# A change to a kernel

A Trainium2 kernel in Tile. Each change is traced through the code before it is run; then its result is given, and at the end why.

## The inputs

From the reference program:

~~~python
D_MODEL = 2048
BATCH = 1
SEQ = 512
DEPTH = 2
GRID_W = 64
CTX_LEN = 256
HEAD_DIM = 128
Q_BLOCK = 128
ROPE_BASE = 10000.0
EPS = 1e-6
NEG_INF = -1e30
A_HEADS = 8
A_QK_DIM = 64
A_V_DIM = 128
B_HEADS = 8
B_KV_HEADS = 2
WINDOW = 128
NBAND = (WINDOW + Q_BLOCK - 1) // Q_BLOCK
PAD = NBAND * Q_BLOCK
BAND = (2 * NBAND + 1) * Q_BLOCK
C_HEADS = 8
C_KV_HEADS = 2
D_HEADS = 8
D_Q_RANK = 512
D_KV_RANK = 256
D_NOPE = 128
D_ROPE = 64
D_V = 128
A_Q = A_HEADS * 2 * A_QK_DIM
A_K = A_HEADS * 2 * A_QK_DIM
A_V = A_HEADS * A_V_DIM
A_IN = A_Q + A_K + A_V
B_Q = B_HEADS * HEAD_DIM
B_K = B_KV_HEADS * HEAD_DIM
B_V = B_KV_HEADS * HEAD_DIM
B_IN = B_Q + B_K + B_V
C_Q = C_HEADS * HEAD_DIM
C_K = C_KV_HEADS * HEAD_DIM
C_V = C_KV_HEADS * HEAD_DIM
C_IN = C_Q + C_K + C_V
D_IN = D_Q_RANK + D_KV_RANK + D_ROPE
MIX_WIDTH = A_HEADS * A_V_DIM + B_HEADS * HEAD_DIM
EVEN_IN = A_IN + B_IN + MIX_WIDTH
ODD_IN = C_IN + D_IN + MIX_WIDTH
N_EVEN = (DEPTH + 1) // 2
N_ODD = DEPTH // 2
def setup_inputs(seed: int = 0) -> dict:
    key = jax.random.key(seed)
    ks = jax.random.split(key, 23)
    n = lambda k, shape, s: jax.random.normal(k, shape, jnp.float32) * s
    gain = lambda k, shape: 1.0 + 0.02 * jax.random.normal(k, shape, jnp.float32)
    return {
        "x": n(ks[0], (BATCH, SEQ, D_MODEL), 1.0),
        "c": n(ks[1], (BATCH, D_MODEL), 1.0),
        "ctx": n(ks[2], (BATCH, CTX_LEN, D_MODEL), 1.0),
        "c_ctx": n(ks[3], (D_MODEL,), 1.0),
        "w_mod": n(ks[4], (DEPTH, D_MODEL, 3 * D_MODEL), 0.5 * D_MODEL ** -0.5),
        "b_mod": n(ks[5], (DEPTH, 3 * D_MODEL), 0.01),
        "norm_g": gain(ks[6], (DEPTH, D_MODEL)),
        "w_o": n(ks[7], (DEPTH, MIX_WIDTH, D_MODEL), MIX_WIDTH ** -0.5),
        "final_g": gain(ks[8], (D_MODEL,)),
        "e_w_in": n(ks[9], (N_EVEN, D_MODEL, EVEN_IN), D_MODEL ** -0.5),
        "a_lam_q1": n(ks[10], (N_EVEN, A_QK_DIM), 0.1),
        "a_lam_k1": n(ks[11], (N_EVEN, A_QK_DIM), 0.1),
        "a_lam_q2": n(ks[12], (N_EVEN, A_QK_DIM), 0.1),
        "a_lam_k2": n(ks[13], (N_EVEN, A_QK_DIM), 0.1),
        "a_sub_g": gain(ks[14], (N_EVEN, A_V_DIM)),
        "b_sink": n(ks[15], (N_EVEN, B_HEADS), 1.0),
        "o_w_in": n(ks[16], (N_ODD, D_MODEL, ODD_IN), D_MODEL ** -0.5),
        "c_q_g": gain(ks[17], (N_ODD, HEAD_DIM)),
        "c_k_g": gain(ks[18], (N_ODD, HEAD_DIM)),
        "d_q_a_g": gain(ks[19], (N_ODD, D_Q_RANK)),
        "d_kv_a_g": gain(ks[20], (N_ODD, D_KV_RANK)),
        "d_w_q_b": n(ks[21], (N_ODD, D_Q_RANK, D_HEADS * (D_NOPE + D_ROPE)), D_Q_RANK ** -0.5),
        "d_w_kv_b": n(ks[22], (N_ODD, D_KV_RANK, D_HEADS * (D_NOPE + D_V)), D_KV_RANK ** -0.5),
    }
def setup_inputs(seed=0):
    import zlib
    import numpy as np
    out = dict(_drawn_inputs(seed))
    spreads = {}
    factors = {'b_mod': 8.0,
     'norm_g': 8.0,
     'final_g': 23.87,
     'a_lam_q1': 8.0,
     'a_lam_k1': 3.508,
     'a_lam_q2': 200.0,
     'a_lam_k2': 3.92,
     'a_sub_g': 8.0,
     'b_sink': 8.0,
     'c_q_g': 8.0,
     'c_k_g': 8.0,
     'd_q_a_g': 8.0,
     'd_kv_a_g': 8.0,
     'd_w_q_b': 5.155}
    for name, (base, spread) in spreads.items():
        noise = np.random.default_rng([zlib.crc32(name.encode()), seed]).standard_normal(out[name].shape)
        drawn = base * np.exp(spread * noise) if base else spread * noise
        out[name] = __import__('jax').numpy.asarray(drawn.astype(out[name].dtype))
    for name, factor in factors.items():
        out[name] = (out[name] * factor).astype(out[name].dtype)
    return out
~~~

## The kernel

This version passes the check below. Parts that the changes do not touch are left out, as marked.

~~~python
# ... lines 1 to 3 stand in the diff
import concourse.tile as tile
from concourse import mybir
from concourse._compat import with_exitstack
F32 = mybir.dt.float32
F32R = mybir.dt.float32r
AF = mybir.ActivationFunctionType
ALU = mybir.AluOpType
AX = mybir.AxisListType
PSUM = bass.MemoryType.PSUM
DRAM = bass.MemoryType.DRAM
P = 128
D_MODEL = 2048
NCH = D_MODEL // P
SEQ = 512
CTX = 256
TOK = SEQ + CTX
EPS = 1e-6
NEG = -1e30
GRID_W = 64
A_Q0, A_K0, A_V0 = 0, 1024, 2048
B_Q0, B_K0, B_V0 = 3072, 4096, 4352
E_G0 = 4608
C_Q0, C_K0, C_V0 = 0, 1024, 1280
D_CQ0, D_CKV0, D_KPE0 = 1536, 2048, 2304
O_G0 = 2432
LAM_INIT = 0.2
V_C, V_CC, V_NG, V_SUB, V_CQ, V_CK, V_QA, V_KVA, V_FG = 0, 16, 32, 64, 65, 66, 67, 71, 73
NV1 = 89
@with_exitstack
def trunk_kernel(ctx: ExitStack, tc: tile.TileContext, T):
    nc = tc.nc
    out = T["out"]
    const = ctx.enter_context(tc.tile_pool(name="const", bufs=1))
    hp = ctx.enter_context(tc.tile_pool(name="hp", bufs=32))
    wp = ctx.enter_context(tc.tile_pool(name="wp", bufs=4))
    sm = ctx.enter_context(tc.tile_pool(name="sm", bufs=6))
    dr = ctx.enter_context(tc.tile_pool(name="dr", bufs=1, space=DRAM))
    psj = ctx.enter_context(tc.tile_pool(name="psj", bufs=3, space=PSUM))
    pss = ctx.enter_context(tc.tile_pool(name="pss", bufs=1, space=PSUM))
    pst = ctx.enter_context(tc.tile_pool(name="pst", bufs=2, space=PSUM))
    pso = ctx.enter_context(tc.tile_pool(name="pso", bufs=1, space=PSUM))
    att = ExitStack()
    sp = {}
    for nme, bufs in (("s3", 11), ("tm", 3), ("ep", 3), ("pp", 1)):
        sp[nme] = att.enter_context(tc.tile_pool(name=nme, bufs=bufs))
    def sbanks():
        return pss.tile([P, 1024], F32, tag="S", name="S")
    def slot(name):
        return sp["s3"].tile([P, TOK], F32, tag="s3", name=name)
    def slotr(name):
        return sp["s3"].tile([P, TOK], F32R, tag="s3", name=name)
    def oslot(name):
        return sp["s3"].tile([P, TOK], F32, tag="o", name=name, bufs=2)
    def sgslot(name):
        return sp["s3"].tile([P, TOK], F32, tag="sg", name=name, bufs=2)
    def tmp(name):
        return sp["tm"].tile([P, TOK], F32, tag="tmp", name=name)
    def hslot(name, dt=F32R):
        return hp.tile([P, TOK], dt, tag="hT", name=name)
    x1d = [dr.tile([P, SEQ], F32, name=f"x1d{j}") for j in range(NCH)]
    xad = [dr.tile([P, TOK], F32, name=f"xad{j}") for j in range(NCH)]
    yd = [[dr.tile([P, TOK], F32, name=f"yd{l}_{j}") for j in range(NCH)] for l in range(2)]
    sgd = [dr.tile([P, SEQ], F32, name=f"sgd{j}") for j in range(8)]
    vrow = sp["ep"].tile([P, TOK], F32, name="e")[:, 0:2 * P]
# ... lines 68 to 72 left out
    ident = identr.bitcast(F32)
# ... lines 74 to 77 left out
    tp = pst.tile([P, 512], F32, name="T")
    nc.tensor.transpose(out=tp[:, :NV1], in_=vrow[:NV1, 0:P], identity=ident[:NV1, :NV1])
    nc.vector.tensor_copy(vcol, tp[:, :NV1])
    tp = pst.tile([P, 512], F32, name="T")
# ... lines 82 to 96 left out
    def mod_finish(l, k0, nk, src, nv=2):
# ... lines 98 to 105 left out
    def mod_first(k):
        acc = pst.tile([P, 512], F32, name="T")
        for sec in range(2):
            at = 0
            while at < NCH:
                if sec == 0 and k < 14:
                    n = min(6, NCH - at)
                    raw = hslot("mraw0", F32)
                elif (at > 0) == (sec > 0):
                    n = 8
                    raw = wp.tile([P, 1024], F32, name="mraw", bufs=2)
                else:
                    n = 8
                    raw = sp["pp"].tile([P, 6, 256], F32, tag="ptl" if (k % 2 if k < 14 else sec) else "pth", name="mraw1")
                    raw = raw.rearrange("p a b -> p (a b)")
                rv = raw[:, :n * P].rearrange("p (k c) -> p k c", k=n)
                last_raw[0] = nc.sync.dma_start(raw[:, :n * P], T["wm0"][k, sec][:, at * P:(at + n) * P])
                for i in range(n):
                    j = (at + i) % 4
                    nc.tensor.matmul(acc[32 * j:32 * j + 32, P * sec:P * sec + P], lhsT=sil[:, at + i, :],
                                     rhs=rv[:, i, :], start=(at + i < 4), stop=(at + i >= NCH - 4),
                                     tile_position=(0, 32 * j))
                at += n
                if sec == 0 or at < NCH:
                    yield
        asb = sp["ep"].tile([P, TOK], F32, name="e")[:, 0:256]
        nc.scalar.copy(asb, acc[:, :256])
        mp = acc[:, 256:260].rearrange("p (s v) -> p s v", s=2)
        for sec in range(2):
            nc.tensor.matmul(mp[:, sec, :], lhsT=asb[:, P * sec:P * sec + P], rhs=sel, start=True, stop=True)
        for sec in range(2):
            mod_finish(0, k + NCH * (1 - sec), 1, mp[:, sec:sec + 1, :])
        yield
    def mod_later(l, b, nv, behind=None):
        macc = sm.tile([P, 2, 512], F32, name="macc", bufs=1)
        for r in range(8):
            raw = wp.tile([P, 1024], F32, name="mraw", bufs=2)
            rv = raw.rearrange("p (k c) -> p k c", k=2)
            with tc.issue_after(behind.ins) if behind is not None else nullcontext():
                nc.sync.dma_start(raw, T["wm1"][b + 4 if l else b - 8, r])
            for i in range(2):
                for v in range(nv):
                    sc = silc[:, 16 * v + 2 * r + i:16 * v + 2 * r + i + 1]
                    if r == 0 and i == 0:
                        nc.scalar.mul(macc[:, v, :], rv[:, i, :], sc)
                    elif v == 1:
                        nc.scalar.mul(rv[:, i, :], rv[:, i, :], sc)
                        nc.gpsimd.tensor_tensor(macc[:, v, :], macc[:, v, :], rv[:, i, :], op=ALU.add)
# ... lines 154 to 161 stand in the diff
                at = 4 * i + 2 * v
                nc.tensor.matmul(mp[:, at:at + 2], lhsT=macc[:, v, 128 * i:128 * i + 128],
                                 rhs=ones[:, 0:2], start=True, stop=True)
        mod_finish(l, 4 * b, 4, mp[:, 0:16].rearrange("p (a v o) -> p a v o", v=2, o=2)[:, :, 0:nv, 0], nv)
        yield
    def shift(l, k, v):
        return modc[l][:, k, v:v + 1]
    def ascale(l, k, v):
        return modc[l][:, NCH + k, v:v + 1]
    def gatec(l, k, v):
        return modc[l][:, 2 * NCH + k, v:v + 1]
    hT = []
    last_x = None
    def later():
        for b in range(8, 12):
            yield from mod_later(0, b, 2)
        for b in (4, 5, 6, 7, 0, 1, 2, 3):
            yield from mod_later(1, b, 2)
        for b in range(8, 12):
            yield from mod_later(1, b, 1, last_x)
# ... lines 182 to 188 stand in the diff
    def sub(o, a, h):
        nc.vector.tensor_tensor(o, a, h.bitcast(F32), op=ALU.subtract)
    def spread_to(dst, cols, ts):
        for i, t in enumerate(ts):
            nc.tensor.matmul(dst[:, P * i:P * i + P], lhsT=cols[:, 2 * t:2 * t + 1].broadcast_to([P, P]), rhs=ident,
                             start=True, stop=True)
    def spread(cols, dst):
        for ts in ((0, 1, 2, 3), (4, 5)):
            tp = psj.tile([P, 512], F32, name="J")
            spread_to(tp, cols, ts)
            nc.vector.tensor_copy(dst[:, P * ts[0]:P * ts[-1] + P], tp[:, :P * len(ts)])
    def jbank():
        return psj.tile([P, 512], F32, name="J")
    def tbank():
        return pst.tile([P, 512], F32, name="T")
    def rstd_cols(accs, ts, dim, name, bank=jbank):
        mp = bank()
        steps = [(a, t) for a in accs for t in ts]
        for i, (a, t) in enumerate(steps):
            nc.tensor.matmul(mp[:, 2 * t:2 * t + 2], lhsT=a[:, P * t:P * t + P], rhs=ones[:, 0:2],
                             start=(i == 0), stop=(i == len(steps) - 1))
        rs = sm.tile([P, 12], F32, name=name, bufs=2)
        n = 2 * len(ts)
        nc.scalar.activation(rs[:, :n], mp[:, :n], AF.Sqrt, bias=epsc, scale=1.0 / dim)
        nc.vector.reciprocal(rs[:, :n], rs[:, :n])
        return rs
    def wsplit(rv, nk):
        res = []
        for k0 in range(0, nk, 4):
            n = min(4, nk - k0)
            wh = wp.tile([P, 4, P], F32R, name="wh", bufs=4)
            wl = wp.tile([P, 4, P], F32R, name="wl", bufs=4)
            nc.scalar.copy(wh[:, :n, :], rv[:, k0:k0 + n, :])
            sub(wl[:, :n, :], rv[:, k0:k0 + n, :], wh[:, :n, :])
            res += [(wh[:, i, :], wl[:, i, :]) for i in range(n)]
        return res
    def wraw(w, col, k0, nk, raw=None):
        if raw is None:
            raw = wp.tile([P, 1024], F32, name="wraw", bufs=3)
        nc.sync.dma_start(raw[:, :nk * P], w[col // P][:, k0 * P:(k0 + nk) * P])
        return raw[:, :nk * P].rearrange("p (k c) -> p k c", k=nk)
    def mm_step(lat, cx, wk, xk, first, last, opens=True, closes=True, at=(0, 512)):
        wh, wl = wk
        xh, xl = xk
        regs = [(lat, *at)] + ([(cx, 512, 768)] if cx is not None else [])
        for o, c0, c1 in regs:
            nc.tensor.matmul(o, lhsT=wh, rhs=xh[:, c0:c1], start=first and (opens or o is lat), stop=False)
            nc.tensor.matmul(o, lhsT=wh, rhs=xl[:, c0:c1], start=False, stop=False)
        for o, c0, c1 in regs:
            nc.tensor.matmul(o, lhsT=wl, rhs=xh[:, c0:c1], start=False, stop=last and (closes or o is lat))
    def proj(w, col, xs=None, lat_only=False, at=(0, 512)):
        xs = hT if xs is None else xs
        n = len(xs)
        lat = psj.tile([P, 512], F32, name="J")[:, :at[1] - at[0]]
        cx = None if lat_only else psj.tile([P, 512], F32, name="J")[:, :256]
        for k0 in range(0, n, 8):
            nk = min(8, n - k0)
            ws = wsplit(wraw(w, col, k0, nk), nk)
            for i in range(nk):
                mm_step(lat, cx, ws[i], xs[k0 + i], k0 + i == 0, k0 + i == n - 1, at=at)
        return lat, cx
    xT = []
    ss = sp["ep"].tile([P, TOK], F32, name="e")
    for k in range(NCH):
# ... lines 253 to 255 left out
        sq = ss if k == 0 else sp["ep"].tile([P, TOK], F32, name="e")
# ... lines 257 to 260 left out
    rs0 = sp["ep"].tile([P, TOK], F32, name="e")
# ... lines 262 to 274 left out
    nlam = const.tile([P, 1], F32, name="nlam")
    nc.vector.scalar_tensor_tensor(nlam, lam2[:, 1:2], -LAM_INIT, lam2[:, 0:1], op0=ALU.add, op1=ALU.subtract)
    subc = const.tile([P, 1], F32, name="subc")
    nc.vector.tensor_scalar(subc, vcol[:, V_SUB:V_SUB + 1], 0.5 * (1.0 - LAM_INIT), None, op0=ALU.mult)
    cs = {}
    def load_cs(dim):
        for nme in ("cos", "sin"):
            t = const.tile([P, SEQ], F32, tag=nme, name=f"{nme}{dim}")
            nc.sync.dma_start(t, T[f"{nme}{dim}"])
            cs[nme] = t
# ... lines 285 to 288 left out
    halves = ((0, 0, 512), (1, 512, 768))
    def make_h(l, k, xk, rs, xn, first):
        (nc.gpsimd if k % 3 else nc.vector).tensor_tensor(xn, xk, rs, op=ALU.mult)
        h = hslot(f"h{l}_{k}")
        lo = hslot(f"l{l}_{k}")
        for v, c0, c1 in halves:
            a = ascale(l, k, v) if first == "norm" else 1.0
            nc.scalar.activation(h[:, c0:c1], xn[:, c0:c1], AF.Identity, bias=shift(l, k, v), scale=a)
        for v, c0, c1 in halves:
# ... lines 298 to 308 left out
    o_start = pso.tile([P, 512], F32, name="O")
    start_cols = (A_K0, A_Q0, A_V0, E_G0)
    start_ps = [(psj.tile([P, 512], F32, name="J") if i < 3 else o_start, s_start[:, 256 * i:256 * i + 256])
                for i in range(4)]
    hs = [None] * NCH
    ws4 = [None] * 4
    for k in range(2):
        for _ in mod_first(k):
# ... lines 317 to 320 left out
        for i, (lat, cx) in enumerate(start_ps):
            if k % 4 == 0:
                raw = sm.tile([P, 2, 512], F32, name="macc", bufs=1).rearrange("p a b -> p (a b)") if i == 3 else None
# ... lines 324 to 326 left out
        for _ in nxt:
# ... lines 328 to 330 left out
    xT = None
    hT.extend(hs)
    def rope(r, dim):
        cos, sin = cs["cos"], cs["sin"]
# ... lines 335 to 342 left out
        return sp["ep"].tile([P, TOK], F32, tag="e", name=name)
    def roped(pl, pc, dim, mk=tmp):
        r = mk("r")
        nc.scalar.copy(r[:, :512], pl)
        if pc is not None:
            nc.scalar.copy(r[:, 512:768], pc)
        rope(r, dim)
        return r
    def q_stacks(r, n, mk):
        qa, qb = mk("qa"), mk("qb")
        nc.scalar.copy(qa[0:64, :n], r[0:64, :n])
        nc.scalar.copy(qb[64:128, :n], r[64:128, :n])
        sub(qa[64:128, :n], r[0:64, :n], qa[0:64, :n])
        sub(qb[0:64, :n], r[64:128, :n], qb[64:128, :n])
        return qa, qb
    def k_stacks(r, mk):
        res = []
        for m in range(2):
            rows = slice(64 * m, 64 * m + 64)
            h, lo = mk("kh"), mk("kl")
            for o in (64 * m, 64 - 64 * m):
                nc.scalar.copy(h[o:o + 64, :], r[rows, :])
            for o in (64 * m, 64 - 64 * m):
                sub(lo[o:o + 64, :], r[rows, :], h[rows, :])
            res.append((h, lo))
        return res
    def split(r, n, mk, name):
        h, lo = mk(name + "h"), mk(name + "l")
        nc.scalar.copy(h[:, :n], r[:, :n])
        sub(lo[:, :n], r[:, :n], h[:, :n])
        return h, lo
    def v_tokens(pl, pc, mk, mke=tmp):
        ev = mke("ev")
        nc.scalar.copy(ev[:, :512], pl)
        nc.scalar.copy(ev[:, 512:768], pc)
        vh, vl = mk("vh"), mk("vl")
        for c0, c1 in ((0, 512), (512, 768)):
            tp = psj.tile([P, 512], F32, name="J")
            for c in range(c0, c1, 128):
                nc.tensor.transpose(out=tp[:, c - c0:c - c0 + 128], in_=ev[:, c:c + 128], identity=ident)
            nc.scalar.copy(vh[:, c0:c1], tp[:, :c1 - c0])
            sub(vl[:, c0:c1], tp[:, :c1 - c0], vh[:, c0:c1])
        return vh, vl
    def silu2(pl, pc, mk):
        sg = mk("sg")
        for ps, c0, c1 in ((pl, 0, 512), (pc, 512, 768)):
            if ps is None:
                continue
            th = tmp("th")
            nc.scalar.activation(th[:, :c1 - c0], ps, AF.Tanh, scale=0.5)
            nc.vector.scalar_tensor_tensor(sg[:, c0:c1], th[:, :c1 - c0], 1.0, ps, op0=ALU.add, op1=ALU.mult)
        return sg
    def scores(passes, lo, hi, masks=()):
        S = sbanks()
        n = len(passes)
        for i, (q, k) in enumerate(passes):
            nc.tensor.matmul(S[:, 256:512], lhsT=q, rhs=k[:, 512:768], start=(i == 0), stop=(i == n - 1))
        end = 512 + 128 * (hi - lo)
        if hi > lo:
            for i, (q, k) in enumerate(passes):
                nc.tensor.matmul(S[:, 512:end], lhsT=q, rhs=k[:, 128 * lo:128 * hi], start=(i == 0),
                                 stop=(i == n - 1 and not masks))
            for i, (blk, m) in enumerate(masks):
                at = 512 + 128 * (blk - lo)
                nc.tensor.matmul(S[:, at:at + 128], lhsT=identr, rhs=trir[:, 128 * m:128 * m + 128], start=False,
                                 stop=(i == len(masks) - 1))
        return S[:, 256:end]
    def softmax(S, scale, neg, sink=None):
        n = S.shape[-1]
        mc = sm.tile([P, 1], F32, name="mc")
        nc.vector.reduce_max(mc, S, axis=AX.X)
        nb = sm.tile([P, 1], F32, name="nb")
        if sink is not None:
            nc.vector.tensor_scalar(nb, mc, neg, nsink[:, sink:sink + 1], op0=ALU.mult, op1=ALU.min)
        else:
            nc.vector.tensor_scalar(nb, mc, neg, None, op0=ALU.mult)
        e = sp["ep"].tile([P, TOK], F32, name="e")[:, :n]
        r = sm.tile([P, 1], F32, name="rd")
        den = sm.tile([P, 1], F32, name="den")
        nc.scalar.activation(e, S, AF.Exp, bias=nb, scale=scale, accum_out=den)
        if sink is not None:
            es = sm.tile([P, 1], F32, name="es")
            nc.scalar.activation(es, sinkc[:, sink:sink + 1], AF.Exp, bias=nb)
            nc.vector.tensor_tensor(den, den, es, op=ALU.add)
        nc.vector.reciprocal(r, den)
        return e, r
    def p_tiles():
        return (sp["pp"].tile([P, 6, 256], F32R, name="pth"), sp["pp"].tile([P, 6, 256], F32R, name="ptl"))
    def p_pieces(nb):
        return [(0, nb)] if nb <= 2 else [(0, 2), (2, nb)]
    def p_transpose(e, pt, u):
        nb = e.shape[-1] // 128
        for b0, b1 in p_pieces(nb):
            tp = pst.tile([P, 512], F32, name="T")
            for b in range(b0, b1):
                nc.tensor.transpose(out=tp[:, 128 * (b - b0):128 * (b - b0) + 128],
                                    in_=e[:, 128 * b:128 * b + 128], identity=ident)
            tv = tp[:, :128 * (b1 - b0)].rearrange("p (b q) -> p b q", q=128)
            ph, pl = (t[:, b0:b1, 128 * u:128 * u + 128] for t in pt)
            nc.scalar.copy(ph, tv)
            sub(pl, tv, ph)
    def av(o, vh, vl, pt, blocks):
        cols = [slice(128 * kb, 128 * kb + 128) for kb in blocks]
        steps = []
        for b0, b1 in p_pieces(len(blocks)):
            for i in range(b0, b1):
                steps += [(vh, 0, i), (vl, 0, i)]
            steps += [(vh, 1, i) for i in range(b0, b1)]
        for n, (v, part, i) in enumerate(steps):
            nc.tensor.matmul(o, lhsT=v[:, cols[i]], rhs=pt[part][:, i, :], start=(n == 0), stop=(n == len(steps) - 1))
    def passes3(qh, ql, kh, kl, t):
# ... lines 454 to 550 stand in the diff
        return split(y, n, hslot, "y")
    ys = []
    acc1 = slot("acc")
    def out_chunk(j, pl, pc):
        res = slot("res")
        nc.sync.dma_start(res, T["xT"][j])
        nx = slot("nx")
        nc.vector.scalar_tensor_tensor(nx[:, :512], pl, gatec(0, j, 0), res[:, :512], op0=ALU.mult, op1=ALU.add)
        nc.vector.scalar_tensor_tensor(nx[:, 512:768], pc, gatec(0, j, 1), res[:, 512:768], op0=ALU.mult, op1=ALU.add)
        nc.sync.dma_start(x1d[j], nx[:, :512])
        if j == 0:
            sq = acc1
            nc.scalar.square(acc1, nx)
        else:
            sq = tmp("sq")
            nc.scalar.square(sq, nx)
        for v, c0, c1 in halves:
            nc.vector.tensor_scalar(nx[:, c0:c1], nx[:, c0:c1], ascale(1, j, v), None, op0=ALU.mult)
        nc.sync.dma_start(xad[j], nx)
        if 0 < j < NCH - 1:
            nc.gpsimd.tensor_tensor(acc1, acc1, sq, op=ALU.add)
        if j == NCH - 2:
            warm = sm.tile([P, 1], F32, name="warm", bufs=1)
# ... lines 574 to 592 stand in the diff
    s_start = sbanks()
    odd_cols = (C_K0, C_V0, C_Q0)
    odd_ps = [(psj.tile([P, 512], F32, name="J"), s_start[:, 256 * i:256 * i + 256] if i < 2 else None)
              for i in range(3)]
    for k in range(NCH):
        xk = slot("xk")
        last_x = nc.sync.dma_start(xk, xad[k])
        hT[k] = make_h(1, k, xk, rs1, tmp("xn"), "mod")
        for i, (lat, cx) in enumerate(odd_ps):
            if k % 4 == 0:
                ws4[i] = wsplit(wraw(w, odd_cols[i], k, 4), 4)
            mm_step(lat, cx, ws4[i][k % 4], hT[k], k == 0, k == NCH - 1, opens=(i % 2 == 0), closes=(i % 2 == 1))
    def both_signs(cols, f):
        v = cols[:, :8].rearrange("p (t s) -> p t s", s=2)
        for i, g in ((0, f), (1, -f)):
            nc.vector.tensor_scalar(v[:, :, i], v[:, :, i], g, None, op0=ALU.mult)
    def full_attend(kfn, vh, vl, scale_of, sg=None):
        O = pso.tile([P, 512], F32, name="O")
        for pi in range(2):
            pt = p_tiles()
            for u in range(2):
                t = 2 * pi + u
                e, rd = softmax(scores(kfn(t), 0, 4), *scale_of(t))
                nc.vector.tensor_scalar(e, e, rd, None, op0=ALU.mult)
                p_transpose(e, pt, u)
            av(O[:, 256 * pi:256 * pi + 256], vh, vl, pt, KEYS)
        o = oslot("oC")
        if sg is None:
            nc.scalar.mul(o[:, :512], O, 0.5)
        else:
            nc.vector.scalar_tensor_tensor(o[:, :512], O, 0.5, sg[:, :512], op0=ALU.mult, op1=ALU.mult)
        return o
    SC192 = float(192 ** -0.5)
    ckv, cq, dqs = [], [], []
    def d_lowrank():
        for i in range(2):
            pl, pc = proj(w, D_CKV0 + 128 * i)
            t = slot("ckv")
            nc.scalar.copy(t[:, :512], pl)
            nc.scalar.copy(t[:, 512:768], pc)
            ckv.append(t)
        acc = tmp("sq")
        nc.scalar.square(acc, ckv[0])
        sq = tmp("sq")
        nc.scalar.square(sq, ckv[1])
        cols = rstd_cols((acc, sq), range(6), 256, "rsx", tbank)
        for ts in ((0, 1, 2, 3), (4, 5)):
            mp = tbank()
            spread_to(mp, cols, ts)
            c0, c1 = P * ts[0], P * ts[-1] + P
# ... lines 643 to 646 left out
        for i in range(4):
            pl, _ = proj(w, D_CQ0 + 128 * i, lat_only=True)
# ... lines 649 to 652 left out
            else:
                sq = tmp("sq")
# ... lines 655 to 660 left out
    for g in range(2):
        pl, pc = proj(w, C_K0 + 128 * g) if g else odd_ps[0]
        sq = tmp("sq")
# ... lines 664 to 670 left out
        rs = rstd_cols((sq,), range(6), P, "rsx", bank)
        for ts in ((0, 1, 2, 3), (4, 5)):
            mp = bank()
            spread_to(mp, rs, ts)
            c0, c1 = P * ts[0], P * ts[-1] + P
            nc.vector.tensor_tensor(kn[:, c0:c1], kn[:, c0:c1], mp[:, :c1 - c0], op=ALU.mult)
        rope(kn, 128)
        kh, kl = split(kn, TOK, slotr, "k")
        vh, vl = v_tokens(*(proj(w, C_V0 + 128 * g) if g else odd_ps[1]), slotr)
        for hh in range(4):
# ... lines 681 to 683 left out
            pl, _ = proj(w, C_Q0 + 128 * h, lat_only=True) if h else odd_ps[2]
            sq = tmp("sq")
            nc.scalar.square(sq[:, :512], pl)
            ev = tmp("ev")
# ... lines 688 to 694 left out
            sg = silu2(*proj(w, O_G0 + 128 * h, lat_only=True), sgslot)
# ... lines 696 to 708 left out
        ws = wsplit(wraw(wq, 128 * (8 + p2), 0, 4), 4)
        ps = psj.tile([P, 512], F32, name="J")
# ... lines 711 to 715 left out
        h, lo = mk(name + "h"), mk(name + "l")
        for ps, c0, c1 in regs:
# ... lines 718 to 721 left out
        raw = wp.tile([P, 1024], F32, name="wraw", bufs=3)
        rv = raw.rearrange("p (k c) -> p k c", k=2)
        nc.sync.dma_start(raw, wkv[p2])
        ws = []
        for k in range(2):
            wh = wp.tile([P, 4, P], F32R, name="wh", bufs=4)
            wl = wp.tile([P, 4, P], F32R, name="wl", bufs=4)
# ... lines 729 to 732 left out
        cx = psj.tile([P, 512], F32, name="J")
        ks = []
        for u in range(2):
            lat = psj.tile([P, 512], F32, name="J")
# ... lines 737 to 741 left out
            bank = psj.tile([P, 512], F32, name="J")
# ... lines 743 to 758 left out
    for p2 in range(4):
        qa, qb = d_pe(p2)
        ks, vs = d_kv(p2)
# ... lines 762 to 777 left out
    early = [wp.tile([P, 1024], F32, name="mraw", bufs=2) for _ in range(2)]
# ... lines 779 to 781 left out
    ys = []
    wo = T["wo"][1]
    three = [psj.tile([P, 512], F32, name="J") for _ in range(3)]
# ... lines 785 to 791 left out
    fp = ctx.enter_context(tc.tile_pool(name="fp", bufs=3, reuse_waits="tile"))
# ... lines 793 to 801 left out
        pl = proj(wo, 128 * j, xs=ys, lat_only=True, at=(c0, c1))[0] if j > 2 else three[j]
# ... lines 803 to 806 left out
        sq = acc2
# ... lines 808 to 812 left out
        tp = pst.tile([P, 512], F32, name="T")
# ... lines 814 to 820 left out
        ts = range((c1 - c0) // P)
# ... lines 822 to 833 left out
    for c0, c1 in ((0, 256), (256, 512)):
# ... lines 835 to 844 left out
    res = {"xT": np.concatenate([g["x"][0].T, g["ctx"][0].T], axis=1).reshape(NCH, P, TOK)}
# ... lines 846 to 863 left out
    col = (tok % GRID_W).astype(np.float32)
    ang = np.concatenate([row[:, None] * inv[None], col[:, None] * inv[None]], axis=-1)
    cos = np.cos(ang).astype(np.float32).T
    sin = np.sin(ang).astype(np.float32).T
# ... lines 868 to 886 left out
    arrays, T = {}, {}
# ... lines 888 to 894 left out
        T[name] = nc.dram_tensor(f"in_{name}_dram", a.shape, F32, kind="ExternalInput").ap()
# ... lines 896 to 900 left out
~~~

## The check

Each version is built for the chip and then run in the instruction-level simulator with its race detector on. The run must end, and the outputs must be finite and agree with the reference within bounds. A version can fail by a data race, a semaphore race, a deadlock, NaN or inf, wrong values, a read of memory that it has not written, or a refusal by the build. The simulator fills memory that was never written with NaN and refuses most reads of bytes that still belong to an earlier tile. Tile gives a tile its slot at its first write; tiles of one tag take their slots in the order in which the code first writes them, while other ready work may be reordered; a deadlock over slots is found when the kernel is built.

## Change 1, to the kernel above

~~~diff
--- before.py
+++ after.py
@@ -1,3 +1,4 @@
+from collections import deque
 from contextlib import ExitStack, nullcontext
 import numpy as np
 import concourse.bass as bass
@@ -154,8 +155,7 @@
                     else:
                         nc.vector.scalar_tensor_tensor(macc[:, v, :], rv[:, i, :], sc, macc[:, v, :],
                                                        op0=ALU.mult, op1=ALU.add)
-            if r < 7:
-                yield
+            yield
         mp = psj.tile([P, 512], F32, name="J")
         for i in range(4):
             for v in range(nv):
@@ -182,7 +182,7 @@
     bg = later()
     due = [0.0, 0]
     def tick(n):
-        due[0] = due[0] + n if last_x is not None else min(due[0] + n, 96)
+        due[0] = due[0] + n if last_x is not None else min(due[0] + n, 108)
         while due[1] + 1 <= due[0]:
             due[1] += 1
             next(bg, None)
@@ -454,97 +454,253 @@
         c = slice(128 * t, 128 * t + 128)
         return [(qh[:, c], kh), (ql[:, c], kh), (qh[:, c], kl)]
     KEYS = [4, 5, 0, 1, 2, 3]
-    def a_attend(qa, qb, ka, kb, vh, vl):
-        t_all = oslot("oA")
-        for reg, pairs, n in ((512, ((4, 5),), 256), (0, ((0, 1), (2, 3)), 512)):
-            O = pso.tile([P, 512], F32, name="O")
+    def finish(l, j, t_all, sg, n):
+        nc.gpsimd.tensor_tensor(t_all[:, :n], t_all[:, :n], sg[:, :n], op=ALU.mult)
+        nc.sync.dma_start(yd[l][j][:, :n], t_all[:, :n])
+    class Op:
+        def __init__(self, fn, cost, deps=()):
+            self.fn, self.cost, self.deps, self.t = fn, cost, deps, None
+        def ready(self):
+            return max([d.t + lat for d, lat in self.deps], default=0.0)
+    class Block:
+        def __init__(self, col, then):
+            self.col, self.then, self.t = col, then, None
+    clock = [0.0]
+    def part(o, wk, x, c0, c1, first, last):
+        wh, wl = wk
+        xh, xl = x
+        nc.tensor.matmul(o, lhsT=wh, rhs=xh[:, c0:c1], start=first, stop=False)
+        nc.tensor.matmul(o, lhsT=wh, rhs=xl[:, c0:c1], start=False, stop=False)
+        nc.tensor.matmul(o, lhsT=wl, rhs=xh[:, c0:c1], start=False, stop=last)
+    def pace(k, rate=0.09):
+        due[0] = min(due[0] + rate, 108)
+        if due[1] + 1 <= due[0] and (due[1] % 9 != 8 or 4 <= k < 12):
+            due[1] += 1
+            next(bg, None)
+    def steps(blocks):
+        halves = [(b, k0) for b in blocks for k0 in (0, 8)]
+        got = {}
+        for i, (b, k0) in enumerate(halves):
+            for m in (i, i + 1):
+                if m < len(halves) and m not in got:
+                    got[m] = wsplit(wraw(w, halves[m][0].col, halves[m][1], 8), 8)
+            ws = got[i]
+            if k0 == 0:
+                b.lat = psj.tile([P, 512], F32, name="J")
+            for k in range(k0, k0 + 8):
+                part(b.lat, ws[k - k0], hT[k], 0, 512, k == 0, k == NCH - 1)
+                if k == 1:
+                    b.cx = psj.tile([P, 512], F32, name="J")[:, :256]
+                cs_ = () if k == 0 else (0, 1) if k == 1 else (k,)
+                for c in cs_:
+                    part(b.cx, ws[c - k0], hT[c], 512, 768, c == 0, c == NCH - 1)
+                pace(k)
+                clock[0] += .684 + .351 * len(cs_)
+                if k == NCH - 1:
+                    b.then(b.lat, b.cx)
+                    b.t = clock[0]
+                yield
+    def weave(tracks, fill):
+        while any(tracks):
+            heads = [t[0] for t in tracks if t and all(d.t is not None for d, _ in t[0].deps)]
+            op = next((o for o in heads if o.ready() <= clock[0]), None)
+            if op is None:
+                if next(fill, False) is not False:
+                    continue
+                op = min(heads, key=Op.ready)
+                clock[0] = max(clock[0], op.ready())
+            next(t for t in tracks if t and t[0] is op).popleft()
+            op.fn()
+            clock[0] += op.cost
+            op.t = clock[0]
+        for _ in fill:
+            pass
+    track_s, track_t, track_v = deque(), deque(), deque()
+    def v_op(st, blk, lat):
+        def go():
+            st["v"] = st["vh"], st["vl"] = slotr("vh"), slotr("vl")
+            for c0, c1 in ((0, 512), (512, 768)):
+                tp = tbank()
+                for c in range(c0, c1, 128):
+                    nc.tensor.transpose(out=tp[:, c - c0:c - c0 + 128], in_=st["ev"][:, c:c + 128], identity=ident)
+                nc.scalar.copy(st["vh"][:, c0:c1], tp[:, :c1 - c0])
+                sub(st["vl"][:, c0:c1], tp[:, :c1 - c0], st["vh"][:, c0:c1])
+        op = Op(go, .65, [(blk, lat)])
+        track_v.append(op)
+        return op
+    def ev_of(st, mke=tmp):
+        def go(pl, pc):
+            st["ev"] = ev = mke("ev")
+            nc.scalar.copy(ev[:, :512], pl)
+            nc.scalar.copy(ev[:, 512:768], pc)
+        return go
+    def a_ops(h, st, kdep, qdep, vop, gdep):
+        prev = None
+        ends = {}
+        regs = ((512, ((4, 5),), 256), (0, ((0, 1), (2, 3)), 512))
+        for reg, pairs, n in regs:
             for pi, pr in enumerate(pairs):
-                pt = p_tiles()
                 for u, t in enumerate(pr):
                     c = slice(128 * t, 128 * t + 128)
                     lo, hi = (0, 4) if t < 4 else (4, 4)
-                    e1, r1 = softmax(scores([(qa[:, c], k) for k in ka], lo, hi), 0.125, -0.125)
-                    e2, r2 = softmax(scores([(qb[:, c], k) for k in kb], lo, hi), 0.125, -0.125)
-                    nc.vector.tensor_tensor(r2, r2, nlam, op=ALU.mult)
-                    nc.vector.tensor_scalar(e2, e2, r2, None, op0=ALU.mult)
-                    nc.vector.scalar_tensor_tensor(e1, e1, r1, e2, op0=ALU.mult, op1=ALU.add)
-                    p_transpose(e1, pt, u)
-                av(O[:, 256 * pi:256 * pi + 256], vh, vl, pt, KEYS if reg == 0 else KEYS[:2])
-            ov = t_all[:, reg:reg + n]
-            nc.scalar.copy(ov, O[:, :n])
-            sq = sp["ep"].tile([P, 512], F32, name="sqA", bufs=1)
-            nc.scalar.square(sq[:, :n], ov)
+                    big = t < 4
+                    busy = 4.4 if big else 2.8
+                    def s1(t=t, c=c, lo=lo, hi=hi):
+                        st["m1"] = softmax(scores([(st["q"][0][:, c], k) for k in st["k"][0]], lo, hi), 0.125, -0.125)
+                    def s2(t=t, c=c, lo=lo, hi=hi):
+                        e1, r1 = st["m1"]
+                        e2, r2 = softmax(scores([(st["q"][1][:, c], k) for k in st["k"][1]], lo, hi), 0.125, -0.125)
+                        nc.vector.tensor_tensor(r2, r2, nlam, op=ALU.mult)
+                        nc.vector.tensor_scalar(e2, e2, r2, None, op0=ALU.mult)
+                        nc.vector.scalar_tensor_tensor(e1, e1, r1, e2, op0=ALU.mult, op1=ALU.add)
+                        st["e", t] = e1
+                    def tr(u=u, t=t):
+                        if u == 0:
+                            st["pt"] = p_tiles()
+                        p_transpose(st["e", t], st["pt"], u)
+                    cost = .69 if big else .24
+                    a = Op(s1, cost, [prev] if prev else [(kdep, 13.0), (qdep, 13.0)])
+                    b = Op(s2, cost, [(a, busy)])
+                    track_s.extend((a, b))
+                    prev = (b, busy)
+                    tdeps = [(b, 7.4 if big else 4.8)]
+                    if u == 0 and "av" in ends:
+                        tdeps.append((ends["av"], 0.0))
+                    T_ = Op(tr, .65 if big else .22, tdeps)
+                    track_t.append(T_)
+                def avs(reg=reg, pi=pi, n=n, last=pi == len(pairs) - 1):
+                    if pi == 0:
+                        st["O"] = pso.tile([P, 512], F32, name="O")
+                        if reg:
+                            st["o"] = oslot("oA")
+                    O = st["O"]
+                    av(O[:, 256 * pi:256 * pi + 256], *st["v"], st["pt"], KEYS if reg == 0 else KEYS[:2])
+                    if last:
+                        ov = st["o"][:, reg:reg + n]
+                        nc.scalar.copy(ov, O[:, :n])
+                        st["sq"] = sp["ep"].tile([P, 512], F32, name="sqA", bufs=1)
+                        nc.scalar.square(st["sq"][:, :n], ov)
+                ends["av"] = Op(avs, 2.1 if reg == 0 else .7, [(T_, 2.4), (vop, 3.0)])
+                track_t.append(ends["av"])
             ts = range(n // P)
-            rs = rstd_cols((sq,), ts, P, "rsA", tbank)
-            mp = tbank()
-            spread_to(mp, rs, ts)
-            nc.vector.scalar_tensor_tensor(ov, ov, subc, mp[:, :n], op0=ALU.mult, op1=ALU.mult)
-        return t_all
-    def finish(l, j, t_all, sg, n):
-        nc.gpsimd.tensor_tensor(t_all[:, :n], t_all[:, :n], sg[:, :n], op=ALU.mult)
-        nc.sync.dma_start(yd[l][j][:, :n], t_all[:, :n])
-    for h in range(8):
-        first = (lambda i, col: start_ps[i]) if h == 0 else (lambda i, col: proj(w, col + 128 * h))
-        mk = etile if h == 0 else tmp
-        r = roped(*first(0, A_K0), 64)
-        ka, kb = k_stacks(r, slotr)
-        tick(.4 if h else 0)
-        r = roped(*first(1, A_Q0), 64, mk)
-        qa, qb = q_stacks(r, TOK, slotr)
-        tick(.4 if h else 0)
-        vh, vl = v_tokens(*first(2, A_V0), slotr, mk)
-        tick(.4 if h else 0)
-        o = a_attend(qa, qb, ka, kb, vh, vl)
-        sg = silu2(*first(3, E_G0), sgslot)
-        tick(.4 if h else 0)
-        finish(0, h, o, sg, TOK)
-    load_cs(128)
-    SC128 = float(128 ** -0.5)
-    def b_attend(pr, qs, kh, kl, vh, vl, sgs=None):
-        outs = [oslot(f"oB{u}") for u in range(2)]
+            def n1(ts=ts):
+                st["rs"] = rstd_cols((st["sq"],), ts, P, "rsA", tbank)
+            def n2(ts=ts, reg=reg, n=n):
+                mp = tbank()
+                spread_to(mp, st["rs"], ts)
+                ov = st["o"][:, reg:reg + n]
+                nc.vector.scalar_tensor_tensor(ov, ov, subc, mp[:, :n], op0=ALU.mult, op1=ALU.mult)
+                if reg == 0:
+                    finish(0, h, st["o"], st["sg"], TOK)
+            x = Op(n1, .23 * len(ts), [(ends["av"], 2.6)])
+            y = Op(n2, .23 * len(ts), [(x, 3.6)] + ([(gdep, 0.0)] if reg == 0 else []))
+            ends["n2"] = y
+            track_t.extend((x, y))
+    def b_ops(pr, st, qdeps, kdep, vop, gdeps, last):
+        prev = None
+        prev_av = None
         for t in (0, 1, 4, 5, 2, 3):
             if t < 4:
                 lo, hi = max(0, t - 1), min(4, t + 2)
                 masks = ([(t - 1, 0)] if t > 0 else []) + ([(t + 1, 1)] if t < 3 else [])
             else:
                 lo, hi, masks = 4, 4, []
-            pt = p_tiles()
+            nb = 2 + hi - lo
             for u, h in enumerate(pr):
-                e, rd = softmax(scores(passes3(*qs[u], kh, kl, t), lo, hi, masks), SC128, -SC128, sink=h)
-                nc.vector.tensor_scalar(e, e, rd, None, op0=ALU.mult)
-                p_transpose(e, pt, u)
-            O = pso.tile([P, 512], F32, name="O")
-            av(O[:, :256], vh, vl, pt, [4, 5] + list(range(lo, hi)))
-            for u in range(2):
+                def s(t=t, u=u, h=h, lo=lo, hi=hi, masks=masks):
+                    e, rd = softmax(scores(passes3(*st["q", h], *st["k"], t), lo, hi, masks), SC128, -SC128, sink=h)
+                    nc.vector.tensor_scalar(e, e, rd, None, op0=ALU.mult)
+                    st["e", t, u] = e
+                def tr(t=t, u=u):
+                    if u == 0:
+                        st["pt"] = p_tiles()
+                    p_transpose(st["e", t, u], st["pt"], u)
+                busy = 2.9 + .3 * (nb - 2)
+                a = Op(s, .35 + .2 * (nb - 2), [prev] if prev else [(kdep, 13.0)] + [(q, 13.0) for q in qdeps])
+                track_s.append(a)
+                prev = (a, busy)
+                T_ = Op(tr, .11 * nb, [(a, busy + 2.4)] + ([(prev_av, 0.0)] if prev_av and u == 0 else []))
+                track_t.append(T_)
+            def avs(t=t, lo=lo, hi=hi):
+                if t == 0:
+                    st["o"] = [oslot(f"oB{u}") for u in range(2)]
+                O = pso.tile([P, 512], F32, name="O")
+                av(O[:, :256], *st["v"], st["pt"], [4, 5] + list(range(lo, hi)))
                 c = slice(128 * t, 128 * t + 128)
-                if sgs is None:
-                    nc.scalar.mul(outs[u][:, c], O[:, 128 * u:128 * u + 128], 0.5)
-                else:
-                    nc.vector.scalar_tensor_tensor(outs[u][:, c], O[:, 128 * u:128 * u + 128], 0.5, sgs[u][:, c],
-                                                   op0=ALU.mult, op1=ALU.mult)
-        return outs
-    for g in range(2):
-        r = roped(*proj(w, B_K0 + 128 * g), 128)
-        kh, kl = split(r, TOK, slotr, "k")
-        tick(3.5)
-        vh, vl = v_tokens(*proj(w, B_V0 + 128 * g), slotr)
-        tick(3.5)
-        for p2 in range(2):
-            pr = (4 * g + 2 * p2, 4 * g + 2 * p2 + 1)
-            qs = []
-            for h in pr:
-                r = roped(*proj(w, B_Q0 + 128 * h), 128)
-                qs.append(split(r, TOK, slotr, "q"))
-                tick(3.5 * (pr[1] != 7))
-            gates = [lambda h=h: silu2(*proj(w, E_G0 + 128 * (8 + h)), sgslot) for h in pr]
-            if pr[1] == 7:
-                outs = b_attend(pr, qs, kh, kl, vh, vl, [g() for g in gates])
-                continue
-            outs = b_attend(pr, qs, kh, kl, vh, vl)
+                for u, h in enumerate(pr):
+                    o = st["o"][u]
+                    if not last:
+                        nc.scalar.mul(o[:, c], O[:, 128 * u:128 * u + 128], 0.5)
+                    else:
+                        nc.vector.scalar_tensor_tensor(o[:, c], O[:, 128 * u:128 * u + 128], 0.5, st["sg", h][:, c],
+                                                       op0=ALU.mult, op1=ALU.mult)
+            prev_av = Op(avs, .35 * nb, [(T_, 2.2), (vop, 3.0)] + ([(prev_av, 1.6)] if prev_av else [])
+                         + ([(g, 0.0) for g in gdeps] if last else []))
+            track_t.append(prev_av)
+        def fin():
             for u, h in enumerate(pr):
-                sg = gates[u]()
-                tick(3.5)
-                finish(0, 8 + h, outs[u], sg, TOK)
+                finish(0, 8 + h, st["o"][u], st["sg", h], TOK)
+        if not last:
+            track_t.append(Op(fin, 0.0, [(prev_av, 0.0)] + [(g, 0.0) for g in gdeps]))
+    def gate_block(c, st, key="sg"):
+        def then(pl, pc):
+            st[key] = silu2(pl, pc, sgslot)
+        return Block(E_G0 + 128 * c, then)
+    SC128 = float(128 ** -0.5)
+    start = Op(None, 0.0)
+    start.t = 0.0
+    blocks = []
+    stA = [{} for _ in range(8)]
+    ka_kb = lambda r: k_stacks(r, slotr)
+    def a_in(h):
+        st = stA[h]
+        def q_then(pl, pc):
+            st["q"] = q_stacks(roped(pl, pc, 64), TOK, slotr)
+        def k_then(pl, pc):
+            st["k"] = k_stacks(roped(pl, pc, 64), slotr)
+        return [Block(A_Q0 + 128 * h, q_then), Block(A_K0 + 128 * h, k_then), Block(A_V0 + 128 * h, ev_of(st))]
+    st = stA[0]
+    st["k"] = k_stacks(roped(*start_ps[0], 64, etile), slotr)
+    st["q"] = q_stacks(roped(*start_ps[1], 64, etile), TOK, slotr)
+    ev_of(st, etile)(*start_ps[2])
+    st["sg"] = silu2(*start_ps[3], sgslot)
+    a_ops(0, st, start, start, v_op(st, start, 2.0), start)
+    for h in range(1, 8):
+        qb_, kb_, vb_ = a_in(h)
+        g = gate_block(h, stA[h])
+        blocks += [qb_, kb_, vb_, g]
+        a_ops(h, stA[h], kb_, qb_, v_op(stA[h], vb_, 2.6), g)
+    stB = [{} for _ in range(4)]
+    kv = [{} for _ in range(2)]
+    def bq(h):
+        st = stB[h // 2]
+        def then(pl, pc):
+            st["q", h] = split(roped(pl, pc, 128), TOK, slotr, "q")
+        return Block(B_Q0 + 128 * h, then)
+    def bk(g):
+        def then(pl, pc):
+            if g == 0:
+                load_cs(128)
+            kv[g]["k"] = split(roped(pl, pc, 128), TOK, slotr, "k")
+        return Block(B_K0 + 128 * g, then)
+    kbs = [bk(g) for g in range(2)]
+    vbs = [Block(B_V0 + 128 * g, ev_of(kv[g])) for g in range(2)]
+    qbs = [bq(h) for h in range(8)]
+    gbs = [gate_block(8 + h, stB[h // 2], ("sg", h)) for h in range(8)]
+    blocks += [kbs[0], qbs[0], vbs[0], qbs[1], gbs[0], gbs[1], qbs[2], qbs[3],
+               gbs[2], gbs[3], kbs[1], qbs[4], vbs[1], qbs[5], gbs[4], gbs[5], qbs[6], qbs[7], gbs[6], gbs[7]]
+    vops = [v_op(kv[g], vbs[g], 2.6) for g in range(2)]
+    class Both(dict):
+        def __init__(self, a, b):
+            self.a, self.b = a, b
+        def __getitem__(self, key):
+            return self.b[key] if key in ("k", "v") else self.a[key]
+        def __setitem__(self, key, x):
+            self.a[key] = x
+    for p2 in range(4):
+        pr = (2 * p2, 2 * p2 + 1)
+        g = p2 // 2
+        b_ops(pr, Both(stB[p2], kv[g]), [qbs[h] for h in pr], kbs[g], vops[g], [gbs[h] for h in pr], p2 == 3)
     def load_y(l, j, n):
         y = tmp("yin")
         nc.sync.dma_start(y[:, :n], yd[l][j][:, :n])
@@ -574,19 +730,31 @@
             nc.scalar.activation(warm, sq[:, 0:1], AF.Sqrt)
         return sq
     wo = T["wo"][0]
-    two = [psj.tile([P, 512], F32, name="J") for _ in range(3)]
-    for k in range(NCH):
-        ys.append(load_y(0, k, TOK) if k < 14 else split(outs[k - 14], TOK, hslot, "y"))
-        for j in range(2):
-            if k % 8 == 0:
-                ws4[j] = wsplit(wraw(wo, 128 * j, k, 8), 8)
-            mm_step(two[j], two[2][:, 256 * j:256 * j + 256], ws4[j][k % 8], ys[k], k == 0, k == NCH - 1,
-                    opens=(j == 0), closes=(j == 1))
+    two = []
+    def two_steps(ks):
+        for k in ks:
+            if not two:
+                two.extend(psj.tile([P, 512], F32, name="J") for _ in range(3))
+            ys.append(load_y(0, k, TOK) if k < 14 else split(stB[3]["o"][k - 14], TOK, hslot, "y"))
+            for j in range(2):
+                if k % 8 == 0:
+                    ws4[j] = wsplit(wraw(wo, 128 * j, k, 8), 8)
+                mm_step(two[j], two[2][:, 256 * j:256 * j + 256], ws4[j][k % 8], ys[k], k == 0, k == NCH - 1,
+                        opens=(j == 0), closes=(j == 1))
+                clock[0] += 1.035
+                yield
+    def fill():
+        yield from steps(blocks)
+        yield from two_steps(range(14))
+    with tc.manual_schedule(engines={mybir.EngineType.PE}):
+        weave((track_v, track_t, track_s), fill())
+        for _ in two_steps((14, 15)):
+            pass
     for j in range(NCH):
         pl, pc = proj(wo, 128 * j, xs=ys) if j > 1 else (two[j], two[2][:, 256 * j:256 * j + 256])
         sq = out_chunk(j, pl, pc)
-        tick(2)
-    tick(96 - due[1])
+        tick(2.6)
+    tick(108 - due[1])
     w = T["ow"]
     rs1 = etile("rs1")
     spread(rstd_cols((acc1, sq), range(6), D_MODEL, "rsx"), rs1)
~~~

### Trace

1. Hunks in order.
 - Import of `deque`.
 - `mod_later` yields after every r, so one call takes 9 `next` calls instead of 8.
 - The `tick` cap goes from 96 to 108.
 - The attention loops become `Op`/`Block` objects in `track_v`, `track_t` and `track_s`, mixed with the projections of `steps`. This touches tags s3 (11 slots), tmp (3), e (3), o (2) and sg (2), and PSUM tags J (3 banks), S (2), T (2) and O (1).
 - `v_op` moves from psj to `tbank()`.
 - `two_steps` runs partly inside the fill, all under `manual_schedule` for PE.
 - `tick(2.6)` and `tick(108 - due[1])`.

2. Background generator. Twelve `mod_later` calls precede those that need `last_x`, and 12 × 9 = 108 equals the cap. The ninth `next` takes a psj bank. `pace` allows it only at 4 <= k < 12, where lat and cx hold two of three banks. `steps` adds 48 × 16 × .09 = 69 ticks. `ascale(1, j)` needs 45 for j = 0..3 and 72 for j = 12..15, and 69 + 12 × 2.6 exceeds 72. Later ticks for the last four calls are in left-out lines, so nothing is concluded from them.

3. Weights. `wsplit` of 8 takes two wh and two wl. Halves i and i+1 fill four slots, and half i+2 waits only for reads already earlier in PE order. `two_steps` takes four again, after the last half. This closes.

4. Could `load_y` be traced before `finish`? Blocks cost 16.56 each. Pair 2 starts 13 after block 14 of B and lasts about 55, while the fill reaches `two_steps` only after block 20, over 99 of clock later. `yd[0][12]` is read 12 steps further on. This closes.

5. Last B pair: `avs` waits for gates 6 and 7 while `track_s` may run ahead on three e slots. By hand from q7's end: s(t0,0) at 13.5, s(t0,1) 18.0, s(t1,0) 22.6, s(t1,1) 28.2, s(t4,0) 33.3, s(t4,1) 36.7. The gate block ends at 38.1, and s(t5,0) is ready only at 39.97. The fourth e waits for a transpose, but no later score precedes that transpose on PE. It closes narrowly.

6. Tag s3 for head 0 and head 1. The first writes in code order are k0 (4), q0 (2), v0 (2), q1 (2), k1 (4), v1 (2), since `a_in` returns Q, K, V. The v1 tiles are allocations 15 and 16 against 11 slots, so vh needs four earlier tiles freed. The question is whether PE can free four before it needs what v1 holds.

7. Who frees them: `s1` reads `st["q"][0]` and `st["k"][0]` (3 tiles), `s2` reads the other 3, and v0 is read by `avs`. After s1(t3) three are free. The fourth comes only with s2(t3), the last score of head 0, or with the last av.

8. Head 0 in `weave`. Fill steps cost .684 at k = 0, 1.386 at k = 1, and 1.035 otherwise.
 - vop0 at 2.07, s1(t4) at 13.07, s2(t4) 16.42, s1(t5) 19.76, tr(t4) 22.07, s2(t5) 23.33, s1(t0) 26.67, tr(t5) 28.40.
 - avs of reg 512 at 31.72, then s2(t0) at 32.42, ending 33.11. n1 at 35.18. Fill step 32 (K1 done) ends at 37.71; s1(t1) follows.
 - n2 at 40.47, tr(t0) 40.93, s2(t1) 43.65 ending 44.34, s1(t2) 49.52, tr(t1) 52.28 ending 52.93.
 - s2(t2) at 55.00 ending 55.69, then avs (ready at 55.33), ending 57.79.

9. The next stretch decides. s1(t3) is ready at 55.69 + 4.4 = 60.09. Fill steps 46 to 48 bring the clock to 60.89, and step 48 is the end of block V1, so its `b.t` is 60.89. s1(t3) runs and ends at 61.58, so s2(t3) is ready at 65.98. vop(1) is ready at 60.89 + 2.6 = 63.49 and tr(t2) at 55.69 + 7.4 = 63.09. Step 49 gives 62.26, where neither is ready. Step 50 gives 63.65, where both are. The call is `weave((track_v, track_t, track_s), ...)` and takes the first ready head, so vop(1) goes first, ending 64.30. Then tr(t2) ends at 64.95. s2(t3) comes only at 65.98 or later.

10. PE order is therefore vop(1), tr(t2), s2(t3). vop(1) transposes `ev` into two `tbank()` tiles, which are both T banks. The first leaves through `nc.scalar.copy(st["vh"][:, c0:c1], tp...)`, whose target is s3 allocation 15. With k1's four tiles ahead of it in tag order, 14 allocations use the 11 slots plus the three freed. vh has no slot, so neither T bank is released.

11. tr(t2) does `tp = pst.tile(...)` and needs a T bank. PE is under the manual schedule, so s2(t3) cannot pass it. s2(t3) would free kb and qb, and the last av, which depends on the transposes of t2 and t3, would free v0. The cycle is vh slot → s2(t3) → tr(t2) → T bank → copy into vh. Could another s3 tile be free? `ev` and `r` come from `etile` or `tmp`, and o and sg are separate tags, so the printed lines show none.

12. Later heads: from K_h's end, V_{h+1} is five blocks (82.8) away while the scores need about 13 + 53, so the shortage is peculiar to head 0, whose scores start 13 after clock zero with only three blocks of lead.

13. Weighing. Operands stay legal and Tile supplies data ordering. The slot and bank cycle in steps 8 to 11 follows from a fixed trace-time clock, hence on every schedule, and would be met while building. The weak point is the hand arithmetic, where vop(1) and tr(t2) become ready in the same step. The forecast is a deadlock over slots.

Verdict before the run: it deadlocks (chance of passing: 17 in 100).

### Result

The version deadlocked.

~~~text
DeadlockException: Deadlock detected!
Tile cos128_8486 (needed by I-8487, InstDMACopy from kernel.py::283) is waiting for a slot of tag 'cos' of pool 'const' (bufs=1); all of that tag's slots are held by cos64_1743.
Tile sin128_8488 (needed by I-8489, InstDMACopy from kernel.py::283) is waiting for a slot of tag 'sin' of pool 'const' (bufs=1); all of that tag's slots are held by sin64_1745.
Tile macc_3499 (needed by I-3502, InstActivation from kernel.py::151) is waiting for a slot of tag 'macc' (without tag= or offset=, a tile's tag is its name) of pool 'sm' (bufs=1); all of that tag's slots are held by macc_1916.
Tile mraw_3843 (needed by I-3844, InstDMACopy from kernel.py::146) is waiting for a slot of tag 'mraw' (without tag= or offset=, a tile's tag is its name) of pool 'wp' (bufs=2); all of that tag's slots are held by mraw_3500, mraw_3681.
Tile wh_2630 (needed by I-2632, InstTensorCopy from kernel.py::221) is waiting for a slot of tag 'wh' (without tag= or offset=, a tile's tag is its name) of pool 'wp' (bufs=4); all of that tag's slots are held by wh_2345, wh_2349, wh_2490, wh_2494.
Tile T_2528 (needed by I-2529, InstMatmult from kernel.py::438) is waiting for a slot of tag 'T' (without tag= or offset=, a tile's tag is its name) of pool 'pst' (bufs=2); all of that tag's slots are held by T_2514, T_2521.
Tile vh_2512 (needed by I-2519, InstTensorCopy from kernel.py::526) is waiting for a slot of tag 's3' of pool 's3' (bufs=11); all of that tag's slots are held by kh_1763, kh_2214, kh_2220, kl_1764, kl_2215, kl_2221, qa_1985, qb_1780, qb_1986, vh_1832, vl_1833.
Tile wraw_3090 (needed by I-3091, InstDMACopy from kernel.py::228) is waiting for a slot of tag 'wraw' (without tag= or offset=, a tile's tag is its name) of pool 'wp' (bufs=3); all of that tag's slots are held by wraw_2628, wraw_2775, wraw_2928.
If the tiles on a line above must be live at the same time, raise bufs= for their tag or give some of them another tag.
[cut]
~~~

## Trying a fix

Steps 9 to 11 found it. T_2514 and T_2521 are the V transposes of head 1; vh_2512 cannot leave them because kh_1763, kl_1764 and qb_1780 still await s2(t3), which stands behind T_2528 in PE order. The repair must trace that score before the V operation.

~~~diff
--- before.py
+++ after.py
@@ -597,4 +597,5 @@
             ends["n2"] = y
             track_t.extend((x, y))
+        return prev[0]
     def b_ops(pr, st, qdeps, kdep, vop, gdeps, last):
         prev = None
@@ -665,10 +666,12 @@
     ev_of(st, etile)(*start_ps[2])
     st["sg"] = silu2(*start_ps[3], sgslot)
-    a_ops(0, st, start, start, v_op(st, start, 2.0), start)
+    tail = a_ops(0, st, start, start, v_op(st, start, 2.0), start)
     for h in range(1, 8):
         qb_, kb_, vb_ = a_in(h)
         g = gate_block(h, stA[h])
         blocks += [qb_, kb_, vb_, g]
-        a_ops(h, stA[h], kb_, qb_, v_op(stA[h], vb_, 2.6), g)
+        vop = v_op(stA[h], vb_, 2.6)
+        vop.deps.append((tail, 0.0))
+        tail = a_ops(h, stA[h], kb_, qb_, vop, g)
     stB = [{} for _ in range(4)]
     kv = [{} for _ in range(2)]
~~~

s2(t3) frees three s3 slots and vh and vl take two, so both T banks drain. The transposes of t2 then precede the V operation of head 1. The V input keeps its tmp tile a few clock units longer, with one block before the next gate. Later heads have a margin of over ten units, so the dependency should rarely bind. The risk is a second slot cycle that this one hid, in the B pairs or in left-out lines with the longer background calls. Chance of passing: 66 in 100.

The patched version passed the check.

The run confirms that tracing s2(t3) before head 1's V operation is enough for the check; it was not run on a chip. It cures the fault and gives up only head 1's early V transposes. "vh_2512 cannot leave them" is garbled: the copy into vh_2512 lacks a slot, so it cannot empty the banks. "The repair must trace that score before the V operation" is too strict: this cycle is already gone if s2(t3) stands before tr(t2) on PE, even with the V operation first. The same edge for later A heads is not proven alone. `vops` for the B groups has none and rests on clock distance.

## Why change 1 failed

The rule is Tile's slot order, which the check states and the message confirms: under a hand-fixed PE order, a bank may not depend on a slot whose release stands behind that bank's next user. The passing kernel emitted all of `a_attend` for one head before the next head's `v_tokens`, so every reader of the old tiles came earlier in the code, and no manual schedule fixed PE's order.

On a chip. The build stops while the instructions are being ordered, so no program exists and nothing reaches a chip.

The trace in hindsight. The forecast of the trace was right, with the right cause; steps 8 to 10 decided it. Step 4 has one false count: "`yd[0][12]` is read 12 steps further on". `two_steps` yields twice per k, so it is 24 fill steps; the conclusion stands.

The result settles step 13's doubt about vop(1) and tr(t2), which become ready in the same step: T_2514 and T_2521 are held while T_2528 waits, so the V operation came first. Step 12's "peculiar to head 0" was not tested alone, since the patched version also orders the later A heads; it left the B groups' V operations as they were, and these passed. Step 2 left the last four `mod_later` calls to left-out lines, and the patched version passed with them unchanged.

To carry over. When a change fixes PE's order by hand and lets one head's V transposes move among another head's scores, count the slots of the shared tag at that point. Check that no reader whose completion must free a slot is queued on PE behind an instruction waiting for a PSUM bank that only the blocked copy can empty.
